# A change to a kernel

A Trainium2 kernel in raw Bass. Each change is traced through the code before it is run; then its result is given, and at the end why.

## The inputs

From the reference program:

~~~python
D_MODEL = 2048
BATCH = 1
SEQ = 256
DEPTH = 1
CHUNK = 64
HEAD_DIM = 128
SWA_Q_HEADS = 8
SWA_KV_HEADS = 2
WINDOW = 128
WINDOW_CHUNKS = WINDOW // CHUNK
SB_HEADS = 8
SB_BLOCK = 128
DN_HEADS = 8
DN_CONV = 4
SWA_Q_W = SWA_Q_HEADS * HEAD_DIM
SWA_KV_W = SWA_KV_HEADS * HEAD_DIM
SB_W = SB_HEADS * HEAD_DIM
DN_W = DN_HEADS * HEAD_DIM
IN_WIDTHS = (SWA_Q_W, SWA_KV_W, SWA_KV_W,
             SB_W, SB_W, SB_W,
             3 * DN_W, DN_HEADS, DN_HEADS, DN_W,
             D_MODEL, D_MODEL, D_MODEL)
N_IN = sum(IN_WIDTHS)
N_GROUPS = 4
EXPERTS_PER_GROUP = 8
N_EXPERTS = N_GROUPS * EXPERTS_PER_GROUP
TOP_K = 2
D_EXPERT = 512
MOE_BLOCK = 128
PLE_DIM = 256
kernel_name = "hybrid_swa_stickbreak_gdn_hiermoe"
~~~

The reference program's inputs, by name, type and shape:

~~~text
x: float32 [1, 256, 2048]
p: float32 [1, 1, 256, 256]
mix_norm: float32 [1, 2048]
w_in: float32 [1, 2048, 14864]
swa_q_norm: float32 [1, 128]
swa_k_norm: float32 [1, 128]
swa_sinks: float32 [1, 8]
sb_q_norm: float32 [1, 128]
sb_k_norm: float32 [1, 128]
dn_conv: float32 [1, 4, 3072]
dn_a_log: float32 [1, 8]
dn_dt_bias: float32 [1, 8]
dn_out_norm: float32 [1, 128]
w_branch_a: float32 [1, 1024, 2048]
w_branch_b: float32 [1, 1024, 2048]
w_branch_c: float32 [1, 1024, 2048]
w_out: float32 [1, 2048, 2048]
ffn_norm: float32 [1, 2048]
w_group: float32 [1, 2048, 4]
b_group: float32 [1, 4]
w_router: float32 [1, 2048, 32]
b_router: float32 [1, 32]
w_e_gate: float32 [1, 32, 2048, 512]
w_e_up: float32 [1, 32, 2048, 512]
w_e_down: float32 [1, 32, 512, 2048]
ple_norm: float32 [1, 2048]
w_ple_gate: float32 [1, 2048, 2048]
w_ple_proj: float32 [1, 256, 2048]
~~~

## The kernel

This version passes the check below. Parts that the changes do not touch are left out, as marked.

~~~python
import concourse.bass as bass
from concourse import mybir
from contextlib import ExitStack
F32 = mybir.dt.float32
F32R = mybir.dt.float32r
I32 = mybir.dt.int32
ALU = mybir.AluOpType
ACT = mybir.ActivationFunctionType
AX = mybir.AxisListType
ds = bass.ds
P = 128
D = 2048
KT = D // P
S = 256
TT = S // P
CH = 64
NCH = S // CH
NH = 8
SWQ, SWK, SWV = 0, 1024, 1280
SBQ, SBK, SBV = 1536, 2560, 3584
DNQ, DNK, DNV, DNAB, DNZ = 4608, 5632, 6656, 7680, 7696
GATE = 8720
N_IN = GATE + 3 * D
NE, NG, EPG = 32, 4, 8
DE = 512
WIN = 32
NSLOT = 2 * S
PLE = 256
HS = P ** -0.5
EPS = 1e-6
# ... lines 31 to 37 stand in the diff
def gate_units(i):
    return range(4) if i == 0 else range(6 * i - 2, 6 * i + 2)
def branch_units(i):
    return range(6 * i + 8, 6 * i + 10) if i < 11 else range(70, 72)
def out_units(n):
    return range(NG_U + 4 * n, NG_U + 4 * n + 4)
FIRST = 17
# ... lines 45 to 49 left out
def hybrid_trunk(nc, x, p, mix_norm, w_in, swa_q_norm, swa_k_norm, swa_sinks, sb_q_norm, sb_k_norm, dn_conv,
                 dn_a_log, dn_dt_bias, dn_out_norm, w_branch_a, w_branch_b, w_branch_c, w_out, ffn_norm, w_group,
                 b_group, w_router, b_router, w_e_gate, w_e_up, w_e_down, ple_norm, w_ple_gate, w_ple_proj, out):
    ctx = ExitStack()
    with ctx:
        def sb(name, shape, dt=F32):
            return ctx.enter_context(nc.sbuf_tensor(name, shape, dt))
        sems = {}
# ... lines 58 to 67 stand in the diff
        for b in PL_PIECE:
            base[f"plfull{b}"] = (f"mfull{b}", 16 * (NE // 2 if b < 2 else NE))
        def sem(name):
            name = base.get(name, (name, 0))[0]
            if name not in sems:
                sems[name] = ctx.enter_context(nc.semaphore(name))
            return sems[name]
        def event(name, n):
            name, before = base.get(name, (name, 0))
            return sem(name), n + before
# ... lines 78 to 80 left out
        x_tok = sb("x_tok", [P, TT, D])
        xnT_at = -(-nc.sbuf_base // 32) * 32
        xnT = sb("xnT", [P, KT, S])
# ... lines 84 to 90 left out
        slot = [ring[:, 2048 * s:2048 * s + 2048].rearrange("p (t n) -> p t n", t=KT) for s in range(8)]
# ... lines 92 to 99 left out
        sq_sb, r_sb, qk_sb, qk_dn, vt_sw, sq_dn, r_dn = (tmp(512) for _ in range(7))
        am, smx = tmp(384), tmp(384)
        r_sw = tmp(256)
        za, sp = tmp(384), tmp(384)
        sq_sw, q_sw, decT, attnT, vb = (tmp(256) for _ in range(5))
        pT = tmp(384)
# ... lines 106 to 111 left out
        abw, abT = r_dn.rearrange("p (t n) -> p t n", t=KT), r_sw
        v_sb = v_sb.rearrange("p (t n) -> p t n", t=TT)
        vt_sw = vt_sw.rearrange("p (g n) -> p g n", g=2)
        raw_sb = sb("raw_sb", [P, 2, S])
        raw_dn = sb("raw_dn", [P, 3, 3 + S])
        kT_sw = sb("kT_sw", [P, 2, S])
        hs = sb("hs", [P, F_CONV])
        hc = sb("hc", [P, NF - F_CONV])
        sm = sb("sm", [P, 16])
        up_odd = sb("up_odd", [P, 4096])
        head = sb("head", [P, NF, NH])
        gt = q_sw[:, 0:128].rearrange("p (i n) -> p i n", i=8)
        rows = sb("rows", [1, 64])
        rb = sb("rb", [P, 64])
        gains = sb("gains", [P, 8])
        ng, ngf, ngp, ngr = (sb(n, [P, KT]) for n in ("ng", "ngf", "ngp", "ngr"))
        rs2 = sb("rs2", [P, 8])
        convw = sb("convw", [P, 24, 4])
# ... lines 130 to 138 left out
        wr = sb("wr", [P, KT, NG + NE])
# ... lines 140 to 154 left out
        xw = tail[:, 0:512].rearrange("p (t s) -> p t s", t=KT)
# ... lines 156 to 160 left out
        h_tok = hp[:, :].rearrange("p (t k c) -> p t k c", t=TT, k=KT)
        h_rows = hp[:, :].rearrange("p (t n) -> p t n", t=TT)
        x_n = hp[:, :].rearrange("p (t n) -> p t n", t=TT)
        dump = mo[:, 4096:6144]
        unit_slot = [ring[:, 2048 * i:2048 * i + 2048].rearrange("p (t n) -> p t n", t=4) for i in range(PAIRS)]
        assert xnT_at == x_tok_at + 4 * KT * S
        xhl = nc.alloc_sbuf_tensor_at("xhl", [P, 2, KT, S], F32R, offset=x_tok_at)
        xh, xl = xhl[:, 0], xhl[:, 1]
        wh = [nc.alloc_sbuf_tensor_at(f"wh{p}", [P, KT, P], F32R, offset=ring_at + 8192 * (PAIRS + p)) for p in range(PAIRS)]
        wl = [nc.alloc_sbuf_tensor_at(f"wl{p}", [P, KT, P], F32R, offset=ring_at + 8192 * p) for p in range(PAIRS)]
        x3h = nc.alloc_sbuf_tensor_at("x3h", [P, KT, S], F32R, offset=mo_at + 4 * 4096)
        x3l = nc.alloc_sbuf_tensor_at("x3l", [P, KT, S], F32R, offset=xnT_at)
        plh = [nc.alloc_sbuf_tensor_at(f"plh{i}", [P, 8, 512], F32R, offset=o) for i, o in enumerate((hp_at, ring_at + 16384 * 2))]
        pll = [nc.alloc_sbuf_tensor_at(f"pll{i}", [P, 8, 512], F32R, offset=ring_at + 16384 * PL_PIECE[i]) for i in range(4)]
        x_parts = [xhl[:, i].bitcast(F32) for i in range(2)]
        uh, ul = ([w[:].rearrange("p t n -> p (t n)").rearrange("p (k n) -> p k n", k=4) for w in ws] for ws in (wh, wl))
        oh = nc.alloc_sbuf_tensor_at("oh", [P, 3, NH, S], F32R, offset=ring_at + 4 * 16384)
        ol = nc.alloc_sbuf_tensor_at("ol", [P, 3, NH, S], F32R, offset=mo_at + 4 * 4096)
        mh = nc.alloc_sbuf_tensor_at("mh", [P, KT, S], F32R, offset=mo_at)
        ml = nc.alloc_sbuf_tensor_at("ml", [P, KT, S], F32R, offset=hp_at)
# ... lines 181 to 193 left out
        bank = [ctx.enter_context(nc.psum_tensor(f"bank{i}", [P, 512], F32)) for i in range(8)]
# ... lines 195 to 207 left out
        wpg_v = w_ple_gate.rearrange("a (t p) n -> p (a t) n", p=P)
        wpp_v = w_ple_proj.rearrange("a (t p) n -> p (a t) n", p=P)
        out_v = out.rearrange("a (t p) n -> p (a t) n", p=P)
        def tile_cols(s, h):
            return (DNQ, DNK, DNV, SBV, SBQ, SBK, DNZ, SWQ)[s] + h * P
        ctx.enter_context(nc.allow_non_contiguous_dma(reason="small parameters by partition"))
        block = ctx.enter_context(nc.Block())
# ... lines 215 to 221 stand in the diff
            sp.wait_ge(*event("ab_zero", 1))
            small = [(abw[:, :, 0:16], w_in_v[:, :, DNAB:DNAB + 16]),
                     (rows[0:1, 0:8], dn_dt_bias), (rows[0:1, 8:16], dn_a_log), (rows[0:1, 16:24], swa_sinks),
                     (rows[0:1, 24:28], b_group), (rows[0:1, 28:60], b_router),
                     (gains[:, 0:1], swa_q_norm.rearrange("a p -> p a")),
# ... lines 227 to 243 stand in the diff
                for s in range(8):
                    sp.wait_ge(*event("tile_mm", 8 * h + s + 1))
                    sp.dma_start(slot[s % PAIRS], w_in_v[:, :, ds(tile_cols(s, 1) + (h - 1) * P, P)])\
                        .then_inc(sem(f"full{s % PAIRS}"), 16)
            def unit_load(u):
                if u < PAIRS:
                    sp.wait_ge(*event("tile_mm", 8 * NH + u + 1))
                else:
                    sp.wait_ge(*event("unit_mm", u - PAIRS + 1))
                if u >= NG_U:
                    n, k = (u - NG_U) // 4, 4 * ((u - NG_U) % 4)
                    of = w_out_v[:, k:k + 4, 512 * n:512 * n + 512]
                else:
                    for i in range(12):
                        n, b = i // 3, i % 3
                        if u in gate_units(i):
                            k = 4 * (u - gate_units(i)[0])
                            of = w_in_v[:, k:k + 4, GATE + b * D + 512 * n:GATE + b * D + 512 * n + 512]
                        if u in branch_units(i):
                            k = 4 * (u - branch_units(i)[0])
                            of = w_br_v[b][:, k:k + 4, 512 * n:512 * n + 512]
                sp.dma_start(unit_slot[u % PAIRS], of).then_inc(sem(f"ufull{u % PAIRS}"), 16)
# ... lines 266 to 275 left out
            for u in range(NU):
# ... lines 277 to 279 left out
                if u == 74:
# ... lines 281 to 284 left out
                    sp.dma_start(x_tok[:], x.rearrange("a (t p) n -> p (a t) n", p=P)).then_inc(sem("x_in"), 16)
# ... lines 286 to 296 left out
            sp.dma_start(wpp, wpp_v).then_inc(sem("wpp_in"), 16)
# ... lines 298 to 300 left out
            def later_pieces(h, odd, skip_up=False):
                e = 2 * h + odd
                first = isinstance(h, int) and h == 0
                if not first:
                    before = blocks_before(e - 1)
                    for i in range(3):
                        if skip_up and i == 2:
                            continue
                        sp.wait_ge(*event(f"mused{i}", before))
                        expert_piece(i, e, odd).then_inc(sem(f"mfull{i + 6 * odd}"), 16)
                before = blocks_before(e)
                if first:
                    sp.wait_ge(*event("mused2", before))
                    expert_piece(2, e + 1).then_inc(sem("mfull2"), 16)
                for i in range(3, 6):
                    sp.wait_ge(*event(f"mused{i}" if i < 5 else "y_mm", before))
# ... lines 317 to 323 left out
            before = blocks_before(NE - 1)
            blocks = before + sp.value_load(jobs[0:1, 0, NE - 1:NE], min_val=0, max_val=7) + 1
            for u in range(NPL):
                if u < 4:
                    sp.wait_ge(*event(f"mused{PL_PIECE[u]}", before if u < 2 else blocks))
# ... lines 329 to 332 left out
            for n in range(4):
                for t in range(TT):
                    sp.wait_ge(*event("result", 2 * n + t + 1))
                    sp.dma_start(out_v[:, t, n * 512:n * 512 + 512], x_tok[:, t, n * 512:n * 512 + 512])\
# ... lines 337 to 339 left out
        def _(pool):
            sel_ = pool.affine_select
            pool.iota(ioi, pattern=[[1, NSLOT + WIN]], base=0, channel_multiplier=0)
# ... lines 343 to 349 left out
            pool.drain()
            pool.tensor_copy(iota[:], ioi).then_inc(sem("iota"), 1)
            sel_(out=ident[:], in_=ident[:], compare_op=ALU.not_equal, fill=1.0, base=0, pattern=[[-1, P]],
                 channel_multiplier=1).then_inc(sem("ident"), 1)
            sel_(out=negL[:], in_=nones[:], compare_op=ALU.is_ge, fill=0.0, base=0, pattern=[[-1, P]], channel_multiplier=1)
            sel_(out=upper[:], in_=ones[:], compare_op=ALU.is_gt, fill=0.0, base=0, pattern=[[1, P]], channel_multiplier=-1)
            for b in (0, 2):
                sel_(out=capsb[:, b, :], in_=capsb[:, b, :], compare_op=ALU.is_gt, fill=-BIG, base=0,
                     pattern=[[1, P]], channel_multiplier=-1)
            sel_(out=capdn, in_=capdn, compare_op=ALU.is_ge, fill=-BIG, base=0, pattern=[[1, P]], channel_multiplier=-1)
            sel_(out=nmask, in_=nones[:], compare_op=ALU.is_gt, fill=0.0, base=0, pattern=[[1, P]], channel_multiplier=-1)
            sel_(out=cumc, in_=ones[:], compare_op=ALU.is_ge, fill=0.0, base=0, pattern=[[1, P]], channel_multiplier=-1)
            sel_(out=sufc, in_=ones[:], compare_op=ALU.is_gt, fill=0.0, base=0, pattern=[[-1, P]], channel_multiplier=1)
            pool.drain()
            pool.memset(masksw[CH:P, 1, CH:P], -BIG)
            pool.drain()
            pool.memset(masksw[0:CH, 0, CH:P], -BIG)
            pool.memset(masksw[0:CH, 2, CH:P], -BIG)
            pool.drain()
            pool.memset(masksw[:, 1, 0:CH], -BIG)
            pool.tensor_scalar(desc[:, 0:NG], iota[:, 0:NG], -1.0, float(NG), ALU.mult, ALU.add)
            pool.tensor_scalar(desc[:, NG:NG + NE], iota[:, 0:NE], -1.0, float(NE), ALU.mult, ALU.add)
            pool.tensor_scalar(thr[:], iota[0:NE, 0:8], float(WIN), float(WIN), ALU.mult, ALU.add)
            pool.drain().then_inc(sem("consts"), 1)
            def lo(p, t):
                pool.wait_ge(*event("w_hi", t + 1))
                pool.tensor_tensor(wl[p][:], slot[p], wh[p][:], ALU.subtract).then_inc(sem("w_lo"), 1)
            for k in range(0, KT, 4):
                pool.wait_ge(*event("x_hi", k // 4 + 1))
                pool.tensor_tensor(xl[:, k:k + 4, 0:P], xnT[:, k:k + 4, 0:P], xh[:, k:k + 4, 0:P], ALU.subtract)\
                    .then_inc(sem("x_lo0"), 1)
            lo(1, 1)
            def lo_pieces(p, t):
                pool.wait_ge(*event("w_hi", t + 1))
                for k in range(0, KT, 4):
                    i = pool.tensor_tensor(wl[p][:, k:k + 4, :], slot[p][:, k:k + 4, :], wh[p][:, k:k + 4, :], ALU.subtract)
                i.then_inc(sem("w_lo"), 1)
# ... lines 387 to 394 left out
            pool.memset(ysb, 0.0)
            pool.drain().then_inc(sem("y"), 1)
        @block.tensor
        def _(pe):
            mm = pe.matmul
            pe.wait_ge(*event("ident", 1))
            def transposes(src, ready, evac, base):
# ... lines 402 to 408 stand in the diff
                        m = pe.transpose(bank[2 + i % 4][:, j * P:j * P + P], src(t, k + j), ident[:])
                    m.then_inc(sem(evac + "_in"), 1)
            transposes(lambda t, k: x_n[:, t, k * P:k * P + P], "x_n", "xnT", 0)
            def tile(to, p, t, lo, part=0, parts=1, hold=None):
                steps = [(w_, x_, k) for w_, x_ in ((wh[p], xh), (wh[p], xl), (wl[p], xh)) for k in range(KT)]
                n = len(steps) // parts
                if part == 0:
# ... lines 416 to 433 stand in the diff
            tile(bank[1][:, S:2 * S], 3, 3, ("v_lo", 3)).then_inc(sem("tile_mm"), 1)
            pe.wait_ge(*event("small_in", 16 * SMALL))
            pe.wait_ge(*event("consts", 1))
            mm(bank[6][:, 0:60], ones[0:1, :], rows[0:1, 0:60], start=True, stop=True).then_inc(sem("rows_bc"), 1)
            for k0 in range(0, KT, 4):
                for i, x_ in enumerate(x_parts):
                    for j in range(4):
                        m = mm(bank[7][32 * j:32 * j + 32, 0:S], abw[:, k0 + j, :], x_[:, k0 + j, :], start=(k0 + i == 0),
                               stop=(k0 == KT - 4 and i == 1))
            m.then_inc(sem("abT"), 1)
            pe.wait_ge(*event("v_raw", 1))
# ... lines 445 to 448 left out
            def wide(h, q, hold=None):
                s = q // 4
                p, to = s % PAIRS, bank[s % 2]
                if q % 4 == 0:
                    if not (isinstance(h, int) and 8 * h + s < 2):
                        pe.wait_ge(*event("raw", 8 * h + s - 1))
                    pe.wait_ge(*event("w_hi", 8 * h + s + PRO + 1))
                for i in range(*PIECES[q % 4]):
                    if i == KT:
                        pe.wait_ge(*(event("v_lo", 4 * h + s // 2 + 4) if s % 2 == 0 else event("w_lo", 4 * h + s // 2 + 2)))
                    if hold and i == PIECES[q % 4][1] - 1:
                        hold()
                    if i < KT:
                        m = mm(to[:].rearrange("p (a n) -> p a n", a=2), wh[p][:, i, :], xhl[:, :, i, :], start=(i == 0), stop=False,
                               skip_group_check=True)
                    else:
                        m = mm(to[:, 0:S], wl[p][:, i - KT, :], xh[:, i - KT, :], start=False, stop=(i == 2 * KT - 1),
                               skip_group_check=True)
                if q % 4 == 3:
                    m.then_inc(sem("tile_mm"), 1)
            def mix(m, n, dense):
# ... lines 470 to 488 left out
                mm(bank[3][:, 0:S], kk[:, 0:P], qk_sb[:, 0:S], start=True, stop=False, skip_group_check=True)
                mm(bank[3][:, S:S + P], kk[:, P:S], qk_sb[:, P:S], start=False, stop=False, skip_group_check=True)\
# ... lines 491 to 507 left out
                kT = kT_sw[:, ds(m // 4, 1), :].rearrange("p a s -> p (a s)")
# ... lines 509 to 526 left out
                for r in range(6):
                    dense(13 + r, lambda: (pe.wait_ge(*event("dn_round", 6 * n - 5 + r)),
                                           pe.wait_ge(*event("dn_roundp", 6 * n - 5 + r))))
                    for t in range(TT):
                        for i, rows_ in enumerate(BLOCKS):
                            if r < 5:
                                w_ = powT[rows_, t, 0, :] if r else nT[rows_, t, CH * i:CH * i + CH]
# ... lines 534 to 549 left out
                    if r == 1:
# ... lines 551 to 553 left out
                        mm(bank[2][:, S + P:2 * S], v_sb[:, 1, :], am[:, S:3 * P], start=False, stop=True,
                           skip_group_check=True).then_inc(sem("sb_av"), 1)
# ... lines 556 to 592 left out
            pe.wait_ge(*event("kT_sw", 1))
            wide(0, 0)
            pe.wait_ge(*event("abT_sb", 1))
            pe.wait_ge(*event("rb", 1))
# ... lines 597 to 615 left out
            def unit(u, to, hi, lo, k0, first, last, a=0, b=24, hold=None):
                p = u % PAIRS
                steps = [(x_, w_, t, k) for x_, w_ in ((hi, uh), (lo, uh), (hi, ul)) for t in range(TT) for k in range(4)]
                if a == 0:
                    pe.wait_ge(*event("u_hi", u + 1))
                for j in range(a, b):
                    x_, w_, t, k = steps[j]
                    if j == 16 and u == 1:
                        pe.wait_ge(*event("w_lo", 4 * NH + 2))
# ... lines 625 to 628 left out
                    m = mm(to[t][:], x_(k0 + k, t), w_[p][:, k, :], start=(first and j < 8 and k == 0),
# ... lines 630 to 633 left out
            def gate_unit(i, j, a=0, b=24, hold=None):
                unit(gate_units(i)[j], bank[2 * (i % 2):2 * (i % 2) + 2], lambda k, t: xh[:, k, tok(t)],
                     lambda k, t: xl[:, k, tok(t)], 4 * j, j == 0, j == 3, a, b, hold)
# ... lines 637 to 679 left out
            def x1_transposes(n):
                for t in range(TT):
                    pe.wait_ge(*event("x1", 2 * n + t + 1))
                    if n:
                        pe.wait_ge(*event("x1T", 2 * n - 1 + t))
                    for j in range(4):
                        m = pe.transpose(bank[4 + t][:, j * P:j * P + P], x_tok[:, t, (4 * n + j) * P:(4 * n + j) * P + P], ident[:])
# ... lines 687 to 692 stand in the diff
                if n == 2:
                    m.then_inc(sem("lT_mm"), 1)
                else:
                    m.then_inc(sem("lT_part"), 1)
            for n in range(4):
                pe.wait_ge(*event("gsig", 22 + 2 * n if n < 2 else 24))
                if n >= 2:
# ... lines 700 to 725 left out
            pe.wait_ge(*event("chosen", 1))
# ... lines 727 to 729 left out
            mm(bank[7][:, 0:32], upper[:], O[:, 0, :], start=True, stop=False, skip_group_check=True)
            mm(bank[7][:, 32:64], upper[:], O[:, 1, :], start=False, stop=False, skip_group_check=True)
            mm(bank[7][:, 32:64], ones[:], O[:, 0, :], start=False, stop=False, skip_group_check=True)
            pe.wait_ge(*event("windows", 1))
            for t in range(TT):
                m = mm(bank[7][:, t * 32:t * 32 + 32], cntb, upper[0:NE, 0:NE], start=False, stop=(t == 1),
                       skip_group_check=True)
# ... lines 737 to 816 left out
            pe.wait_ge(*event("wpp_in", 16))
# ... lines 818 to 836 left out
            def chunk_T(i):
                t, j = i // 4, i % 4
                pe.wait_ge(*event("x2_last", i + 1))
                for k in range(4):
                    m = pe.transpose(bank[CHUNK_BANK[i]][:, k * P:k * P + P],
                                     x_tok[:, t, (4 * j + k) * P:(4 * j + k) * P + P], ident[:])
                m.then_inc(sem("x3T_in"), 1)
            def ple_mm(u, t, product, ks=range(8), first=False, last=False):
                x_, w_ = ((x3h, plh[u % 2]), (x3l, plh[u % 2]), (x3h, pll[u % 4]))[product]
                for k in ks:
                    m = mm(bank[ACC_BANK[u // 2] + t][:], x_[:, 8 * (u % 2) + k, t * P:t * P + P], w_[:, k, :],
# ... lines 848 to 894 left out
        def _(act):
            def f(out, in_, func, **kw):
                return act.activation(out, in_, func, **kw)
            def load_exp_ln():
                act.add_instruction(mybir.InstLoadActFuncSet(act_func_set_id=EXP_LN_SET, name=nc.get_next_instruction_name(),
                                                             engine=mybir.EngineType.Activation))
            def inverse_root(to, of, scale):
                f(to, of, ACT.Ln, scale=scale, bias=epsb[:, 0:1])
                act.drain()
                return f(to, to, ACT.Exp, scale=-0.5)
# ... lines 905 to 914 stand in the diff
                f(wh[p][:], slot[p], ACT.Copy).then_inc(sem("w_hi"), 1)
            def x_hi(t):
                for k in range(0, KT, 4):
# ... lines 918 to 925 stand in the diff
            act.wait_ge(*event("tile_mm", 2))
            f(sq_sb, bank[0][:], ACT.Square).then_inc(sem("ksw_sq"), 1)
            act.wait_ge(*event("ksw_ss", 1))
            inverse_root(r_sb, bank[2][:], 1.0 / P).then_inc(sem("ksw_rt"), 1)
            act.wait_ge(*event("tile_mm", 4))
            f(sq_dn, bank[1][:], ACT.Copy).then_inc(sem("v_raw"), 1)
            hi(0, 0)
            act.wait_ge(*event("abT", 1))
            f(abT, bank[7][:, 0:S], ACT.Copy).then_inc(sem("abT_sb"), 1)
            act.wait_ge(*event("vT", 1))
            f(vt_sw, bank[3][:].rearrange("p (g n) -> p g n", g=2), ACT.Copy).then_inc(sem("vt_sw"), 1)
            hi(0, 1)
            act.wait_ge(*event("ab_v", 1))
            f(gt[:, 1, :], gt[:, 0, :], ACT.Abs)
            f(gt[:, 3, 0:8], rb[:, 8:16], ACT.Exp)
            f(gt[:, 5, :].rearrange("p (t h) -> p t h", t=TT), ab_psum[:, :, 8:16], ACT.Exp, scale=-1.0)
            act.drain()
            f(gt[:, 1, :], gt[:, 1, :], ACT.Exp, scale=-1.0)
            act.drain()
            f(gt[:, 1, :], gt[:, 1, :], ACT.Ln, bias=1.0).then_inc(sem("ab_sp"), 1)
            act.wait_ge(*event("gc_sb", 1))
            f(gt[:, 1, :], gt[:, 6, :], ACT.Exp)
            f(head[:, F_KD:F_KD + 2, :], gt[:, 7, :].rearrange("p (t h) -> p t h", t=TT), ACT.Exp)\
                .then_inc(sem("gc_exp"), 1)
            def decay_rows(i):
                act.wait_ge(*event("diag_mm", i + 1))
                t, hq = i // 4, (i // 2) % 2
                f(Gb[:, 4 * hq:4 * hq + 4, t * P:t * P + P], bank[4][:].rearrange("p (h n) -> p h n", h=4), ACT.Copy)
                act.drain().then_inc(sem("Gb"), 1)
            def mix(n, evac, hi, sigmoid_conv):
                act.drain()
                act.wait_ge(*event("raw", 8 * n - 2))
                f(sq_sb, raw_sb[:, :, :].rearrange("p a s -> p (a s)"), ACT.Square).then_inc(sem("sb_sq"), 1)
                act.wait_ge(*event("dn_silu", n))
                f(sq_dn, cv[:, 0:2 * S], ACT.Square).then_inc(sem("dn_sq"), 1)
                act.wait_ge(*event("raw", 8 * n))
                f(sq_sw, raw_sw, ACT.Square).then_inc(sem("sw_sq"), 1)
                load_exp_ln()
                act.wait_ge(*event("sb_ss", n))
                inverse_root(r_sb, bank[5][:], 1.0 / P).then_inc(sem("sb_rt"), 1)
                evac(0)
                act.wait_ge(*event("head", n))
                act.wait_ge(*event("dn_ss", n))
                inverse_root(r_dn, bank[5][:], 1.0).then_inc(sem("dn_rt"), 1)
                hi(2)
                act.wait_ge(*event("sw_ss", n))
                inverse_root(r_sw, bank[5][:, 0:S], 1.0 / P).then_inc(sem("sw_rt"), 1)
                act.wait_ge(*event("sb_vT", n))
                f(v_sb, bank[2][:, 0:S].rearrange("p (t n) -> p t n", t=TT), ACT.Copy).then_inc(sem("sb_v"), 1)
                hi(3)
# ... lines 976 to 978 left out
                act.drain()
                f(za, za, ACT.Exp, scale=-1.0)
                act.drain()
                f(za, za, ACT.Ln, bias=1.0).then_inc(sem("sb_ln"), 1)
                act.wait_ge(*event("dn_diff", n))
                f(decT, decT, ACT.Exp).then_inc(sem("dn_dec"), 1)
                f(eG, Gb[:, ds(n - 1, 1), P:S].rearrange("p a s -> p (a s)"), ACT.Exp).then_inc(sem("dn_eg"), 1)
                act.wait_ge(*event("dn_kv", n))
                f(kbg, bank[6][:, P:S], ACT.Copy, scale=hs[:, F_BEG + 1:F_BEG + 2])
                f(kdec, bank[6][:, 0:P], ACT.Copy, scale=hs[:, F_KD:F_KD + 1])
                for t in range(TT):
                    i = f(vb[:, t * P:t * P + P], bank[6][:, S + t * P:S + t * P + P], ACT.Copy,
                          scale=hs[:, F_BETA + t:F_BETA + t + 1])
                i.then_inc(sem("dn_kbg"), 1)
                hi(4)
                act.wait_ge(*event("sw_max", n))
                f(smx[:, 0:P], smx[:, 0:P], ACT.Exp, bias=sm[:, 2:3], accum_out=sm[:, 4:5])
                f(smx[:, P:3 * P], smx[:, P:3 * P], ACT.Exp, bias=sm[:, 3:4], accum_out=sm[:, 5:6])
                f(sm[:, 6:8], sm[:, 2:4], ACT.Exp, bias=hs[:, F_SINK:F_SINK + 1]).then_inc(sem("sw_exp"), 1)
                act.wait_ge(*event("sb_amin", n))
                f(am, am, ACT.Exp).then_inc(sem("sb_a"), 1)
# ... lines 1000 to 1002 left out
                f(pm[BLOCKS[1], :, :], nT_psum[BLOCKS[1], :, CH:P], ACT.Copy).then_inc(sem("dn_roundp"), 1)
                f(n21[BLOCKS[1], :, :], nT_psum[BLOCKS[1], :, 0:CH], ACT.Copy).then_inc(sem("dn_n21"), 1)
                act.wait_ge(*event("sw_prT", n))
                f(pT, bank[4][:, 0:384], ACT.Copy).then_inc(sem("sw_pT"), 1)
                hi(5)
                for r in range(5):
                    act.wait_ge(*event("dn_sqr", 6 * n - 5 + r))
                    f(pm[BLOCKS[0], :, :], pm_psum[BLOCKS[1], :, :], ACT.Copy)
                    f(pm[BLOCKS[1], :, :], pm_psum[BLOCKS[0], :, :], ACT.Copy).then_inc(sem("dn_roundp"), 1)
# ... lines 1012 to 1026 left out
                f(yt[0:CH, :, :, :], yt_psum, ACT.Copy).then_inc(sem("dn_yt"), 1)
                evac(4)
                act.wait_ge(*event("dn_w", n))
                f(nwT, bank[7][:, 0:P], ACT.Copy, scale=-1.0).then_inc(sem("dn_nw"), 1)
# ... lines 1031 to 1036 left out
                f(sq_dn[:, 0:S], bank[4][:, 0:S], ACT.Square).then_inc(sem("dn_osq"), 1)
# ... lines 1038 to 1040 left out
                inverse_root(r_dn[:, 0:S], bank[5][:, 0:S], 1.0 / P).then_inc(sem("dn_ort"), 1)
            def conv_sig(n):
                act.wait_ge(*event("dn_conv", n))
# ... lines 1044 to 1050 left out
            with act.Fori(1, NH) as h:
                mix(h, lambda s: None, lambda s: hi(h, s), lambda: conv_sig(h + 1))
            def unit_hi(u):
                act.wait_ge(*event(f"ufull{u % PAIRS}", 16 * (u // PAIRS + 1)))
                f(uh[u % PAIRS], unit_slot[u % PAIRS], ACT.Copy).then_inc(sem("u_hi"), 1)
# ... lines 1056 to 1061 left out
            def merged_hi(n):
                for t in range(TT):
                    act.wait_ge(*event("mT_in", 2 * n + t + 1))
                    f(mh[:, 4 * n:4 * n + 4, t * P:t * P + P], bank[6 + t][:].rearrange("p (k n) -> p k n", k=4), ACT.Copy)\
                        .then_inc(sem("mT_hi"), 1)
            def x1_squares(n):
                for t in range(TT):
                    act.wait_ge(*event("x1", 2 * n + t + 1))
                    f(ysb, x_tok[:, t, n * 512:n * 512 + 512], ACT.Square,
                      accum_out=sm[:, 4 * t + n:4 * t + n + 1])
                    act.drain()
            def o_hi(b):
                f(oh[:, b, :, :], outs[:, b, :, :], ACT.Copy).then_inc(sem("o_hi"), 1)
            mix(NH, lambda s: o_hi(s - 4) if s in (4, 5) else None, unit_hi, lambda: sig(0))
            unit_hi(10)
            act.wait_ge(*event("head", NH + 1))
# ... lines 1078 to 1090 left out
            f(lT, bank[6][0:NG + NE, 0:S], ACT.Copy).then_inc(sem("lT"), 1)
            x1_squares(3)
            for t in range(TT):
                f(sm[:, 8 + 4 * t:12 + 4 * t], sm[:, 4 * t:4 * t + 4], ACT.Copy, accum_out=rs2[:, t:t + 1])
            act.drain()
            inverse_root(rs2[:, 4:6], rs2[:, 0:2], 1.0 / D).then_inc(sem("x1_rms"), 1)
            act.drain()
            for t in range(TT):
                f(h_tok[:, t, :, :], x_tok[:, t, :].rearrange("p (c k) -> p k c", k=KT), ACT.Copy,
                  scale=rs2[:, 4 + t:5 + t]).then_inc(sem("h_tok"), 1)
            act.wait_ge(*event("maxes", 1))
            f(rsm[:, 8, :], rsm[:, 7, :], ACT.Exp)
            for t in range(TT):
                f(lg[:, t, 0:NG], lg[:, t, 0:NG], ACT.Exp, bias=rsm[:, 6, t:t + 1], accum_out=rsm[:, 9, t:t + 1])
            act.drain().then_inc(sem("gexps"), 1)
            def window(v):
# ... lines 1107 to 1109 left out
                f(swT, bank[2][:, 0:S].rearrange("p (t n) -> p t n", t=TT), ACT.Copy).then_inc(sem("swT"), 1)
                act.wait_ge(*event("hT_mm", v))
                f(hT, bank[2][:, S:S + P], ACT.Copy).then_inc(sem("hidT"), 1)
                act.wait_ge(*event("y_mm", v))
                f(ysb, bank[3][:], ACT.Copy).then_inc(sem("y"), 1)
# ... lines 1115 to 1117 left out
                w0 = act.value_load(jobs[0:1, 1, ds(e, 1)], min_val=0, max_val=64)
                with act.Fori(0, more + 1) as w:
                    window(w0 + w + 1)
            def chunk_hi(i):
                t, j = i // 4, i % 4
                act.wait_ge(*event("x3T_in", i + 1))
                f(x3h[:, 4 * j:4 * j + 4, t * P:t * P + P], bank[CHUNK_BANK[i]][:].rearrange("p (k n) -> p k n", k=4), ACT.Copy)\
# ... lines 1125 to 1130 stand in the diff
                        act.wait_ge(*event("plh_used", u - 1))
                        act.wait_ge(*event("p_lo", u - 1))
                for k in range(4 * half, 4 * half + 4):
                    i = f(plh[u % 2][:, k, :], pl_slot[u % 4][:, k, :], ACT.Copy,
                          scale=ngp[:, 8 * (u % 2) + k:8 * (u % 2) + k + 1])
                i.then_inc(sem("p_hi"), 1)
            chunk_hi(0)
# ... lines 1138 to 1149 left out
            for t in range(TT):
                f(dump3, x_tok[:, t, :], ACT.Square, accum_out=rs2[:, t:t + 1])
                act.drain()
            inverse_root(rs2[:, 4:6], rs2[:, 0:2], 1.0 / D)
            act.drain()
            for q in range(4, 8):
                ple_hi(q)
            for n in range(4):
                for t in range(TT):
# ... lines 1159 to 1161 left out
                    f(pe_e[t], bank[ACC_BANK[n] + t][:], ACT.Sigmoid, scale=rs2[:, 4 + t:5 + t]).then_inc(sem("ple_sig"), 1)
# ... lines 1163 to 1165 left out
        def _(dve):
            tt, ts, stt = dve.tensor_tensor, dve.tensor_scalar, dve.scalar_tensor_tensor
            def nxt():
                dve.drain()
            dve.memset(epsb[:], EPS).then_inc(sem("eps"), 1)
            dve.memset(raw_dn[:, :, 0:3], 0.0)
            dve.wait_ge(*event("ident", 1))
            dve.tensor_tensor(ab_sel[:], ident[:, 0:16], ident[:, 32:48], ALU.add)
            dve.drain()
# ... lines 1175 to 1192 stand in the diff
            def lo(p, t):
                dve.wait_ge(*event("w_hi", t + 1))
                tt(wl[p][:], slot[p], wh[p][:], ALU.subtract).then_inc(sem("v_lo"), 1)
            lo(0, 0)
# ... lines 1197 to 1205 stand in the diff
            dve.tensor_copy(rb[:, 0:60], bank[6][:, 0:60]).then_inc(sem("rb"), 1)
            nxt()
            dve.tensor_copy(head[:, F_SINK, :], rb[:, 16:24])
            dve.wait_ge(*event("ksw_rt", 1))
            stt(kT_sw[:].rearrange("p g s -> p (g s)"), bank[0][:], gains[:, 1:2], r_sb, ALU.mult, ALU.mult)\
                .then_inc(sem("kT_sw"), 1)
            lo(0, 4)
# ... lines 1213 to 1215 left out
            tt(g_(0), ab_psum[:, :, 0:8], bc(rb[:, 0:8].unsqueeze(1), [P, TT, 8]), ALU.add).then_inc(sem("ab_v"), 1)
            dve.wait_ge(*event("ab_sp", 1))
            stt(g_(2), g_(0), 0.0, g_(1), ALU.max, ALU.add)
            ts(gt[:, 5, :], gt[:, 5, :], 1.0, None, ALU.add)
            nxt()
            stt(g_(4), g_(2), -1.0, bc(gt[:, 3, 0:8].unsqueeze(1), [P, TT, 8]), ALU.mult, ALU.mult).then_inc(sem("g"), 1)
            dve.reciprocal(head[:, F_BETA:F_BETA + 2, :], g_(5))
            dve.wait_ge(*event("gc", 1))
            dve.tensor_copy(gt[:, 6:8, :].rearrange("p i n -> p (i n)"), bank[7][:, 0:32]).then_inc(sem("gc_sb"), 1)
            nxt()
            ts(head[:, F_NGC:F_NGC + 2, :], g_(6), -1.0, None, ALU.mult)
            dve.wait_ge(*event("gc_exp", 1))
            tt(head[:, F_BEG:F_BEG + 2, :], g_(1), head[:, F_BETA:F_BETA + 2, :], ALU.mult)
            def add_halves(s, h):
                to = (raw_dn[:, 0, 3:], raw_dn[:, 1, 3:], raw_dn[:, 2, 3:], raw_v, raw_sb[:, 0, :], raw_sb[:, 1, :],
                      raw_z, raw_sw)[s]
                dve.wait_ge(*event("tile_mm", 8 * h + s + PRO + 1))
                dve.tensor_reduce(to, bank[s % 2][:].rearrange("p (a n) -> p n a", a=2), AX.X, ALU.add).then_inc(sem("raw"), 1)
            def diag(i):
                t, hq, kind = i // 4, (i // 2) % 2, i % 2
                src = g_(6) if kind == 0 else head[:, F_BETA:F_BETA + 2, :]
# ... lines 1237 to 1263 left out
            dve.wait_ge(*event("vt_sw", 1))
            dve.drain().then_inc(sem("head"), 1)
            def tap(j, n):
                if j == 0:
                    dve.wait_ge(*event("raw", 8 * n - 5))
                    dve.tensor_copy(hc[:], head[:, F_CONV:NF, ds(n - 1, 1)].rearrange("p f a -> p (f a)"))
                nxt()
                for part in range(3):
                    o, w = cv[:, part * S:part * S + S], hc[:, 4 * part + j:4 * part + j + 1]
                    if j == 0:
                        ts(o, raw_dn[:, part, 0:S], w, None, ALU.mult)
                    else:
                        i = stt(o, raw_dn[:, part, j:j + S], w, o, ALU.mult, ALU.add)
                if j == 3:
                    i.then_inc(sem("dn_conv"), 1)
# ... lines 1279 to 1281 left out
            def mix(n, next_tap, next_silu, lo, evac):
                one = ds(n - 1, 1)
                dve.drain()
# ... lines 1285 to 1302 left out
                stt(q_sw, raw_sw, gains[:, 6:7], r_sw, ALU.mult, ALU.mult).then_inc(sem("sw_q"), 1)
                dve.wait_ge(*event("sb_ln", n))
                stt(sp, bank[3][:, 0:384], 0.0, za, ALU.max, ALU.add)
# ... lines 1306 to 1311 left out
                tt(smx, bank[4][:, 0:384], masksw[:].rearrange("p b n -> p (b n)"), ALU.add)
# ... lines 1313 to 1316 left out
                ts(sm[:, 2:4], sm[:, 0:2], hs[:, F_SINK:F_SINK + 1], -1.0, ALU.max, ALU.mult).then_inc(sem("sw_max"), 1)
# ... lines 1318 to 1325 left out
                for i, rows_ in enumerate(BLOCKS):
                    tt(powT[rows_, :, 1, :], nT[rows_, :, CH * i:CH * i + CH],
                       bc(ident[rows_, CH * i:CH * i + CH].unsqueeze(1), [CH, TT, CH]), ALU.add)
# ... lines 1329 to 1333 left out
                tt(sm[:, 8:10], sm[:, 4:6], sm[:, 6:8], ALU.add)
# ... lines 1335 to 1337 left out
                ts(smx[:, 0:P], smx[:, 0:P], sm[:, 10:11], None, ALU.mult)
                ts(smx[:, P:3 * P], smx[:, P:3 * P], sm[:, 11:12], None, ALU.mult).then_inc(sem("sw_pr"), 1)
                evac(2)
                lo(4)
                for r in range(6):
                    dve.wait_ge(*event("dn_sqr", 6 * n - 5 + r))
                    if r < 5:
                        i = dve.tensor_copy(powT[:, :, 0, :], pow_psum[:, :, 0, :])
                        if r:
                            i = tt(powT[:, :, 1, :], pow_psum[:, :, 1, :], powT[:, :, 1, :], ALU.add)
                        i.then_inc(sem("dn_round"), 1)
                    else:
                        for j, rows_ in enumerate(BLOCKS):
                            i = tt(inv[rows_, :, CH * j:CH * j + CH], pow_psum[rows_, :, 1, :], powT[rows_, :, 1, :], ALU.add)
# ... lines 1352 to 1372 left out
                evac(6)
                lo(8)
                evac(7)
                dve.wait_ge(*event("dn_ort", n))
                tt(r_dn[:, 0:S], r_dn[:, 0:S], ez, ALU.mult)
                nxt()
                stt(outs[:, 2, one, :].rearrange("p a s -> p (a s)"), bank[4][:, 0:S], gains[:, 4:5], r_dn[:, 0:S],
# ... lines 1380 to 1385 stand in the diff
                if j == 1:
                    lo(2, 10)
                    add_halves(5, 0)
            silu(1)
            add_halves(6, 0)
            add_halves(7, 0)
            lo(0, 12)
# ... lines 1393 to 1402 left out
            def prod(i):
# ... lines 1404 to 1411 left out
                for t in range(TT):
                    if b:
                        tt(macc[t], macc[t], esig[t], ALU.add).then_inc(sem("merging"), 1)
# ... lines 1415 to 1421 left out
            def x1_add(n):
                dve.wait_ge(*event("unit_mm", out_units(n)[3] + 1))
                dve.wait_ge(*event("x_in", 16))
                for t in range(TT):
                    o = x_tok[:, t, n * 512:n * 512 + 512]
                    tt(o, o, bank[2 * (n % 2) + t][:], ALU.add).then_inc(sem("x1"), 1)
# ... lines 1428 to 1456 left out
            dve.wait_ge(*event("x1_rms", 1))
            for t in range(TT):
                stt(lg[:, t, :], bank[7][:, 36 * t:36 * t + 36], rs2[:, 4 + t:5 + t], rb[:, 24:60], ALU.mult, ALU.add)
# ... lines 1460 to 1500 left out
            tt(R(7), R(4), R(2), ALU.subtract).then_inc(sem("maxes"), 1)
            O = rt[:, 6]
            tt(O, oh1, oh2, ALU.add).then_inc(sem("chosen"), 1)
            dve.wait_ge(*event("pT_mm", 1))
            dve.tensor_copy(kT_sw[:].rearrange("p j s -> p (j s)"), bank[0][:]).then_inc(sem("pT"), 1)
# ... lines 1506 to 1512 left out
            ts(nwb, bc(thr[:, 0:1], [NE, P]), 1.0, None, ALU.add).then_inc(sem("windows"), 1)
            dve.wait_ge(*event("gexps", 1))
# ... lines 1515 to 1530 left out
            ts(posw[:, 0:2, :], rt[:, 9], 1.0, None, ALU.subtract).then_inc(sem("hidden"), 1)
# ... lines 1532 to 1534 left out
            ts(jobs[0:1, 0, :], bank[2][0:1, 64:96], 1.0, None, ALU.subtract).then_inc(sem("jobs"), 1)
# ... lines 1536 to 1541 left out
            def add(v, t):
# ... lines 1543 to 1590 left out
            def chunk_add(i):
# ... lines 1592 to 1594 left out
                tt(o, o, bank[CHUNK_BANK[i]][:], ALU.add).then_inc(sem("x2_last"), 1)
            def chunk_lo(i):
                t, j = i // 4, i % 4
                hi = x3h[:, 4 * j:4 * j + 4, t * P:t * P + P]
# ... lines 1599 to 1616 left out
            def result(n):
                for t in range(TT):
# ... lines 1619 to 1622 left out
                    tt(x_tok[:, t, c], x_tok[:, t, c], pe_e[t], ALU.add).then_inc(sem("result"), 1)
# ... lines 1624 to 1648 left out
~~~

## The check

Each version is built for the chip and then run in the instruction-level simulator with its race detector on. The run must end, and the outputs must be finite and agree with the reference within bounds. A version can fail by a data race, a semaphore race, a deadlock, NaN or inf, wrong values, a read of memory that it has not written, or a refusal by the build. The simulator fills memory that was never written with NaN and refuses most reads of bytes that still belong to an earlier tile.

## Change 1, to the kernel above

~~~diff
--- before.py
+++ after.py
@@ -31,7 +31,7 @@
 BIG = 1e30
 F_NGC, F_BETA, F_BEG, F_KD, F_SINK, F_CONV = 0, 2, 4, 6, 8, 9
 NF = 21
-SMALL = 20
+SMALL, LATE = 11, 9
 EXP_LN_SET = 6
 PAIRS, PRO = 4, 4
 NG_U, NU = 72, 88
@@ -58,10 +58,10 @@
         base = {name: (group, i) for group, names in (
             ("pool_step", ("ab_zero", "iota", "ident", "consts")),
             ("pe_step", ("ksw_ss", "rows_bc", "abT", "vT", "ab_tok", "gc", "lT_mm", "logits", "pT_mm", "counts", "places", "slots")),
-            ("act_step", ("x_rms0", "x_rms", "ksw_sq", "ksw_rt", "v_raw", "abT_sb", "vt_sw", "ab_sp", "gc_exp", "x1_rms", "gexps")),
-            ("dve_step", ("eps", "rb", "kT_sw", "ab_v", "g", "gc_sb", "maxes", "chosen", "pT", "windows",
+            ("act_step", ("x_squares0", "x_rms0", "x_squares1", "x_rms", "x_n1", "ksw_sq", "ksw_rt", "v_raw", "abT_sb", "vt_sw", "ab_sp", "gc_exp", "x1_rms", "gexps")),
+            ("dve_step", ("eps", "x_bias0", "x_n0", "x_bias1", "w_hi0", "rb", "kT_sw", "ab_v", "g", "gc_sb", "maxes", "chosen", "pT", "windows",
                           "jobs"))) for i, name in enumerate(names)}
-        base.update(x3T_in=("xnT_in", 8))
+        base.update(x3T_in=("xnT_in", 8), late_in=("x_in0", 32))
         for b in range(PAIRS):
             base[f"ufull{b}"] = (f"full{b}", 16 * (1 + 2 * NH))
         base["u_hi"], base["u_lo"] = ("w_hi", PRO + 8 * NH), ("v_lo", 4 * NH + 2)
@@ -215,7 +215,9 @@
         @block.sync
         def _(sp):
             for t in range(TT):
-                sp.dma_start(x_tok[:, t, :], x.rearrange("a (t p) n -> p (a t) n", p=P)[:, t, :]).then_inc(sem(f"x_in{t}"), 16)
+                for c in range(0, D, D // 2):
+                    sp.dma_start(x_tok[:, t, c:c + D // 2], x.rearrange("a (t p) n -> p (a t) n", p=P)[:, t, c:c + D // 2])\
+                      .then_inc(sem(f"x_in{t}"), 16)
             sp.dma_start(ng[:], mix_norm.rearrange("a (t p) -> p (a t)", p=P)).then_inc(sem("ng_in"), 16)
             for s, c in enumerate((SWK, SWK + P, SWV, SWV + P)):
                 sp.dma_start(slot[s], w_in_v[:, :, c:c + P]).then_inc(sem(f"full{s}"), 16)
@@ -227,17 +229,19 @@
                      (gains[:, 1:2], swa_k_norm.rearrange("a p -> p a")),
                      (gains[:, 2:3], sb_q_norm.rearrange("a p -> p a")),
                      (gains[:, 3:4], sb_k_norm.rearrange("a p -> p a")),
-                     (gains[:, 4:5], dn_out_norm.rearrange("a p -> p a")),
-                     (ngf[:], ffn_norm.rearrange("a (p t) -> p (a t)", p=P)),
+                     (gains[:, 4:5], dn_out_norm.rearrange("a p -> p a"))]
+            late = [(ngf[:], ffn_norm.rearrange("a (p t) -> p (a t)", p=P)),
                      (ngp[:], ple_norm.rearrange("a (t p) -> p (a t)", p=P)),
                      (ngr[:], ffn_norm.rearrange("a (t p) -> p (a t)", p=P)),
                      (wr[:, :, 0:4], w_group.rearrange("a (t p) n -> p (a t) n", p=P)),
                      (wr[:, :, 4:36], w_router.rearrange("a (t p) n -> p (a t) n", p=P))]
-            small += [(convw[:, :, j:j + 1], dn_conv[:, j, :].rearrange("a (c p) -> p c a", p=P)) for j in range(4)]
+            convs = [(convw[:, :, j:j + 1], dn_conv[:, j, :].rearrange("a (c p) -> p c a", p=P)) for j in range(4)]
             for i, (to, of) in enumerate(small):
                 sp.dma_start(to, of).then_inc(sem("small_in"), 16)
-            assert len(small) == SMALL
+            assert len(small) == SMALL and len(convs + late) == LATE
             for s in range(8):
+                for to, of in (convs if s == 2 else late if s == 4 else []):
+                    sp.dma_start(to, of).then_inc(sem("late_in"), 16)
                 sp.wait_ge(*event("tile_mm", s + 1))
                 sp.dma_start(slot[s % PAIRS], w_in_v[:, :, ds(tile_cols(s, 0), P)]).then_inc(sem(f"full{s % PAIRS}"), 16)
             with sp.Fori(1, NH) as h:
@@ -402,7 +406,7 @@
                 for i in range(8):
                     t, k = i // 4, 4 * (i % 4)
                     if i % 4 == 0:
-                        pe.wait_ge(*event(ready, base // 4 + t + 1))
+                        pe.wait_ge(*event(f"{ready}{t}", 1))
                     if i >= 4:
                         pe.wait_ge(*event(evac, base + i - 3))
                     for j in range(4):
@@ -416,18 +420,30 @@
                     pe.wait_ge(*event("w_hi", t + 1))
                 for i in range(part * n, part * n + n):
                     w_, x_, k = steps[i]
-                    if parts == 1 and i == KT:
-                        pe.wait_ge(*event("x_lo0", 4))
-                        pe.wait_ge(*event("x_lo1", 4))
                     if i == 2 * KT:
                         pe.wait_ge(*event(*lo))
                     if hold and i == part * n + n - 1:
                         hold()
                     m = mm(to, w_[:, k, :], x_[:, k, :], start=(i == 0), stop=(i == len(steps) - 1))
                 return m
-            pe.wait_ge(*event("x_hi", 8))
-            for g in range(2):
-                tile(bank[0][:, g * S:g * S + S], g, g, ("w_lo" if g else "v_lo", 1)).then_inc(sem("tile_mm"), 1)
+            def key_pass(g, w_, x_, part, ready=()):
+                for k in range(KT):
+                    if k % 4 == 0:
+                        for name, before in ready:
+                            pe.wait_ge(*event(name, before + k // 4 + 1))
+                    m = mm(bank[0][:, g * S:g * S + S], w_[:, k, :], x_[:, k, :], start=(g + part + k == 0),
+                           stop=(part == 2 and k == KT - 1), skip_group_check=True)
+                return m
+            pe.wait_ge(*event("w_hi0", 1))
+            key_pass(0, wh[0], xh, 0, (("x_hi", 4),))
+            key_pass(0, wh[0], xl, 1, (("x_lo0", 0), ("x_lo1", 0)))
+            pe.wait_ge(*event("w_hi", 2))
+            key_pass(1, wh[1], xh, 0)
+            pe.wait_ge(*event("v_lo", 1))
+            key_pass(0, wl[0], xh, 2).then_inc(sem("tile_mm"), 1)
+            key_pass(1, wh[1], xl, 1)
+            pe.wait_ge(*event("w_lo", 1))
+            key_pass(1, wl[1], xh, 2).then_inc(sem("tile_mm"), 1)
             tile(bank[1][:, 0:S], 2, 2, ("v_lo", 2)).then_inc(sem("tile_mm"), 1)
             pe.wait_ge(*event("ksw_sq", 1))
             mm(bank[2][:], ones[:], sq_sb, start=True, stop=True).then_inc(sem("ksw_ss"), 1)
@@ -687,6 +703,8 @@
                     m.then_inc(sem("x1T_in"), 1)
             def part_logits(n):
                 pe.wait_ge(*event("x1T", 2 * n + 2))
+                if n == 0:
+                    pe.wait_ge(*event("late_in", 16 * LATE))
                 for k in range(4):
                     m = mm(bank[6][0:NG + NE, 0:S], wr[:, 4 * n + k, :], x1T[n % 2][:, k, :], start=(n + k == 0),
                            stop=(n == 2 and k == 3))
@@ -905,10 +923,18 @@
             load_exp_ln()
             act.wait_ge(*event("eps", 1))
             for t in range(TT):
-                act.wait_ge(*event(f"x_in{t}", 16))
-                f(dump, x_tok[:, t, :], ACT.Square, accum_out=rs2[:, t:t + 1])
+                for i, c in enumerate(range(0, D, D // 2)):
+                    act.wait_ge(*event(f"x_in{t}", 16 * i + 16))
+                    f(dump[:, c:c + D // 2], x_tok[:, t, c:c + D // 2], ACT.Square, accum_out=rs2[:, 2 * i + t:2 * i + t + 1])
+                    d = act.drain()
+                    if i == 0:
+                        d.then_inc(sem(f"x_squares{t}"), 1)
+                act.wait_ge(*event(f"x_bias{t}", 1))
+                f(rs2[:, 4 + t:5 + t], rs2[:, 2 + t:3 + t], ACT.Ln, scale=1.0 / D, bias=rs2[:, 6 + t:7 + t])
                 act.drain()
-                inverse_root(rs2[:, 4 + t:5 + t], rs2[:, t:t + 1], 1.0 / D).then_inc(sem("x_rms" if t else "x_rms0"), 1)
+                f(rs2[:, 4 + t:5 + t], rs2[:, 4 + t:5 + t], ACT.Exp, scale=-0.5).then_inc(sem("x_rms" if t else "x_rms0"), 1)
+            act.drain()
+            f(x_n[:, 1, :], x_tok[:, 1, :], ACT.Copy, scale=rs2[:, 5:6]).then_inc(sem("x_n1"), 1)
             def hi(h, s):
                 p, before = s % PAIRS, 0 if isinstance(h, int) and h < 0 else 1 + 2 * h + s // PAIRS
                 act.wait_ge(*event(f"full{p}", 16 * (before + 1)))
@@ -918,8 +944,9 @@
                     act.wait_ge(*event("xnT", 4 * t + k // 4 + 1))
                     f(xh[:, k:k + 4, t * P:t * P + P], xnT[:, k:k + 4, t * P:t * P + P], ACT.Copy).then_inc(sem("x_hi"), 1)
             x_hi(0)
-            hi(-1, 0)
             x_hi(1)
+            act.wait_ge(*event("w_hi0", 1))
+            act.drain().then_inc(sem("w_hi"), 1)
             hi(-1, 1)
             hi(-1, 2)
             hi(-1, 3)
@@ -1125,6 +1152,8 @@
                     .then_inc(sem("x3_hi"), 1)
             def ple_hi(q):
                 u, half = q // 2, q % 2
+                if q == 0:
+                    act.wait_ge(*event("late_in", 16 * LATE))
                 if half == 0:
                     act.wait_ge(*event(f"plfull{PL_PIECE[u % 4]}", 16 * (u // 4 + 1)))
                     if u >= 2:
@@ -1175,18 +1204,21 @@
             dve.tensor_tensor(ab_sel[:], ab_sel[:], ident[:, 64:80], ALU.add)
             dve.drain()
             dve.tensor_tensor(ab_sel[:], ab_sel[:], ident[:, 96:112], ALU.add)
-            def x_norm(t):
-                dve.wait_ge(*event("x_rms" if t else "x_rms0", 1))
-                ts(x_n[:, t, :], x_tok[:, t, :], rs2[:, 4 + t:5 + t], None, ALU.mult).then_inc(sem("x_n"), 1)
-            x_norm(0)
+            def x_bias(t):
+                dve.wait_ge(*event(f"x_squares{t}", 1))
+                ts(rs2[:, 6 + t:7 + t], rs2[:, t:t + 1], 1.0 / D, EPS, ALU.mult, ALU.add).then_inc(sem(f"x_bias{t}"), 1)
+            x_bias(0)
+            dve.wait_ge(*event("x_rms0", 1))
+            ts(x_n[:, 0, :], x_tok[:, 0, :], rs2[:, 4:5], None, ALU.mult).then_inc(sem("x_n0"), 1)
+            x_bias(1)
             dve.wait_ge(*event("ng_in", 16))
             for i in range(8):
                 t, k = i // 4, 4 * (i % 4)
-                if i == 2:
-                    x_norm(1)
                 dve.wait_ge(*event("xnT_in", i + 1))
                 tt(xnT[:, k:k + 4, t * P:t * P + P], bank[2 + i % 4][:].rearrange("p (k n) -> p k n", k=4),
                    bc(ng[:, k:k + 4].unsqueeze(2), [P, 4, P]), ALU.mult).then_inc(sem("xnT"), 1)
+            dve.wait_ge(*event("full0", 16))
+            dve.tensor_copy(wh[0][:], slot[0]).then_inc(sem("w_hi0"), 1)
             for k in range(0, KT, 4):
                 dve.wait_ge(*event("x_hi", 5 + k // 4))
                 tt(xl[:, k:k + 4, P:S], xnT[:, k:k + 4, P:S], xh[:, k:k + 4, P:S], ALU.subtract).then_inc(sem("x_lo1"), 1)
@@ -1197,9 +1229,6 @@
             lo(2, 2)
             lo(3, 3)
             dve.wait_ge(*event("small_in", 16 * SMALL))
-            for part in range(3):
-                c = F_CONV + 4 * part
-                dve.tensor_copy(head[:, c:c + 4, :], convw[:, 8 * part:8 * part + 8, :].rearrange("p h j -> p j h"))
             ts(gains[:, 5:6], gains[:, 2:3], HS, None, ALU.mult)
             ts(gains[:, 6:7], gains[:, 0:1], HS, None, ALU.mult)
             dve.wait_ge(*event("rows_bc", 1))
@@ -1380,6 +1409,11 @@
                     ALU.mult, ALU.mult).then_inc(sem("head"), 1)
                 lo(9)
             dve.memset(inv[BLOCKS[1], :, 0:CH], 0.0)
+            dve.wait_ge(*event("late_in", 16 * LATE))
+            for part in range(3):
+                c = F_CONV + 4 * part
+                dve.tensor_copy(head[:, c:c + 4, :], convw[:, 8 * part:8 * part + 8, :].rearrange("p h j -> p j h"))
+            nxt()
             add_halves(4, 0)
             for j in range(4):
                 tap(j, 1)
~~~

### Trace

1. Hunks in order.
   - Constants: `SMALL, LATE = 11, 9`.
   - Step names: `x_squares0/1` and `x_n1` join `act_step`; `x_bias0/1`, `x_n0` and `w_hi0` join `dve_step`; `late_in` maps to `x_in0` plus 32.
   - Sync: x is loaded as two column halves per token tile, both on `x_in{t}`; nine small loads move to `late_in`, issued at s == 2 and s == 4.
   - PE: transposes wait on `x_n{t}`; the `x_lo` waits leave `tile`; `key_pass` fills bank 0 in interleaved passes; `part_logits(0)` waits for `late_in`.
   - ACT: squares per half into `rs2`, Ln with a bias column, `x_n[:, 1]` written here; `hi(-1, 0)` becomes a wait and a drain; `ple_hi(0)` waits for `late_in`.
   - DVE: `x_bias`, `x_n0`, the copy into `wh[0]`; the convw copy moves to before `add_halves(4, 0)`.

2. Counts. `small` holds abw, three rows (dt_bias, a_log, sinks), b_group, b_router and five gains: 6 + 5 = 11. `late` has 5 and `convs` 4, total 9. Both halves of the assert hold.

3. Step bases. ACT issues x_squares0, x_rms0, x_squares1, x_rms, x_n1, then ksw_sq, the order of the tuple. DVE issues eps, x_bias0, x_n0, x_bias1, w_hi0, rb, also in order. PE's `f"{ready}{t}"` gives x_n0 (dve_step 3) and x_n1 (act_step 5). Each name waits for its own increment.

4. The x halves. For t = 0, SP issues columns 0:1024 and then 1024:2048, each `.then_inc(sem(f"x_in{t}"), 16)`, with no wait between. ACT does `act.wait_ge(*event(f"x_in{t}", 16 * i + 16))`: 16 for i = 0, then 32. Can 16 be reached by something other than the first DMA's sixteen increments? The slowest dim of each side is 128 partitions, so k = 16 and each of 16 engines posts +1 per DMA. The Trainium skill's page "DMA: Bandwidth & Descriptors" says two DMAs in flight sharing one semaphore let a threshold pass early, since the later DMA's engine completions fill the count. It also says completion is not FIFO per issuing engine. Example: engines 0 to 7 finish both DMAs, giving 8 + 8 = 16, while engines 8 to 15 have landed neither. ACT then squares `x_tok[:, 0, 0:1024]` with partitions 64 to 127 unwritten. Nothing else orders that read: ACT's preceding wait is `eps`, a DVE memset. The same holds for t = 1 on `x_in1`. The wait for 32 is the total and is sound, but comes after the first read.

5. Was that present before? The old code had one DMA of 16 on `x_in0` and one on `x_in1`, each waited in full. `small_in` is waited only at its total, 16 * 11. The `full{s}` reloads are issued only after `tile_mm` shows the previous use over. So the intermediate threshold is new.

6. Does `late_in` on `x_in0` add another ambiguity? The first late DMA goes out after SP waits for tile_mm 2, downstream of both ACT waits on `x_in0`, so those are already past. The three readers wait for 32 + 144 = 176, the full total. That sharing closes.

7. Statistics. t = 0: sums in rs2 columns 0 and 2, bias in 6, result in 4. t = 1: 1, 3, 7, 5. `x_bias` yields sum0/D + EPS and Ln adds sum1/D, so the mean square is complete. The drain before each `x_squares` increment publishes the accumulator, and the second half's drain precedes Ln. The drain before the x_n1 copy covers Exp. Values are right if the data landed.

8. Aliasing of x_tok. `xhl` starts at `x_tok_at`, so xh covers the 16 KiB of x_tok and xl covers xnT. `x_hi(0)` at k = 8 writes bytes of `x_tok[:, 1]`, having waited only for xnT 3. The remaining reader, the x_n1 copy, is earlier on ACT, whose queue is strict FIFO by the Trainium skill's ScalarE and PSUM pages, and its reads stream ahead of the later write. The DVE reader of tile 0 finishes before x_n0, which precedes xnT 1. Closes.

9. `wh[0]`. DVE waits for full0 16 and copies slot 0. ACT waits for w_hi0, drains and increments w_hi to 1; `hi(-1, 1)` gives 2, so later counts are unchanged. `lo(0, 0)` waits for w_hi 1 and subtracts in place over slot 0. DVE's copy needs only xnT work, while ACT's x_hi(1) needs xnT 8, which DVE has issued before it: no cycle.

10. `key_pass`. The first pass waits for x_hi 5 to 8, covering both token tiles; the xl pass waits for x_lo0 and x_lo1 1 to 4. Only g = part = k = 0 starts. That clears the written bits over bank 0, so group 1's first write to columns 256:512 overwrites and later passes add. Group 0's later passes never clear group 1. tile_mm 1 follows the wl[0] pass, the last use of slot 0, and both wh[0] passes before it; tile_mm 2 follows wl[1]. `tile(…, 2, 2, …)` comes after the xl passes on PE, so dropping its waits loses no order.

11. Late readers. DVE waits for 176 before copying convw and does `nxt()` before `tap(0, 1)`. SP reaches the last late issue after tile_mm 4, which is prologue work, so DVE's wait can be met. The PE and ACT readers shown wait too. Uses of ngf and ngr lie in omitted lines and are not judged.

12. Weighing. Arithmetic, PSUM bits, aliasing and progress all close. What remains is step 4: `x_in0 >= 16` and `x_in1 >= 16` can each be met by a mixture of two unordered DMAs, on the first instructions of ACT. It stands in the program on every schedule and carries an early x_tok read with it. The forecast is a semaphore race reported on the x_in waits; the residual doubt is whether the detector treats two DMAs of one queue as ordered.

Verdict before the run: it fails with a semaphore race (chance of passing: 24 in 100).

### Result

The version failed with a semaphore race.

~~~text
SemaphoreRace: Activation (I-6801) waits for semaphore $100 x_in0 >= 16, which can be met by SP (I-73) (incremented it to 16) and also by SP (I-74) (incremented it to 32): on hardware the wait may pass after either.
~~~

## Trying a fix

Step 4 found this. I-73 and I-74 are the two halves of token tile 0 on `x_in0`; Activation's I-6801 is the wait for 16. `x_in1` has the same slip. Each half needs its own count; names whose only uses come much later can lend theirs.

~~~diff
--- before.py
+++ after.py
@@ -62,5 +62,5 @@
             ("dve_step", ("eps", "x_bias0", "x_n0", "x_bias1", "w_hi0", "rb", "kT_sw", "ab_v", "g", "gc_sb", "maxes", "chosen", "pT", "windows",
                           "jobs"))) for i, name in enumerate(names)}
-        base.update(x3T_in=("xnT_in", 8), late_in=("x_in0", 32))
+        base.update(x3T_in=("xnT_in", 8), late_in=("x_in0", 16), x_in=("x_half0", 16), wpp_in=("x_half1", 16))
         for b in range(PAIRS):
             base[f"ufull{b}"] = (f"full{b}", 16 * (1 + 2 * NH))
@@ -218,5 +218,5 @@
                 for c in range(0, D, D // 2):
                     sp.dma_start(x_tok[:, t, c:c + D // 2], x.rearrange("a (t p) n -> p (a t) n", p=P)[:, t, c:c + D // 2])\
-                      .then_inc(sem(f"x_in{t}"), 16)
+                      .then_inc(sem(f"x_half{t}" if c else f"x_in{t}"), 16)
             sp.dma_start(ng[:], mix_norm.rearrange("a (t p) -> p (a t)", p=P)).then_inc(sem("ng_in"), 16)
             for s, c in enumerate((SWK, SWK + P, SWV, SWV + P)):
@@ -925,5 +925,5 @@
             for t in range(TT):
                 for i, c in enumerate(range(0, D, D // 2)):
-                    act.wait_ge(*event(f"x_in{t}", 16 * i + 16))
+                    act.wait_ge(*event(f"x_half{t}" if i else f"x_in{t}", 16))
                     f(dump[:, c:c + D // 2], x_tok[:, t, c:c + D // 2], ACT.Square, accum_out=rs2[:, 2 * i + t:2 * i + t + 1])
                     d = act.drain()
~~~

Each early wait for 16 now counts one DMA. The later `x_in` and `wpp_in` loads continue `x_half0` and `x_half1` from 16, long after ACT's waits, and `late_in` totals 160 on `x_in0`; no semaphore is added. The risk is a fault that the first message hid, in the PSUM passes, the aliasing of `x_tok` or an omitted reader of a late load. The printed order supports passing. Chance of passing: 77 in 100.

The patched version failed with a data race.

~~~text
RaceCondition: Single-core race (core 0)
WRITE(xhl_49) without proper synchronization with prior op READ(x_tok) which is Activation instruction #9, but this WRITE is only synchronized with Activation instructions through #8.
Prior Instruction I-6821 : ACT Activation out=[dt.float32@hp_set+2048:[[4096, 128], [1, 2048]]] in=[dt.float32@x_tok_set+2048:[[4096, 128], [1, 2048]], 0, dt.float32@rs2_set+5:[[8, 128], [1, 1]], 0] func=ActivationFunctionType.Copy  update:S[act_step]++1
Current Instruction I-6827 : ACT Activation wait:S[xnT]>=3 out=[dt.float32r@xhl_49_set+2048:[[8192, 128], [256, 4], [1, 128]]] in=[dt.float32@xnT_set+2048:[[4096, 128], [256, 4], [1, 128]], 0, 1, 0] func=ActivationFunctionType.Copy  update:S[x_hi]++1
~~~

### A second try, on top of the first

The first fault is gone; another that it hid now shows. I-6821, Activation instruction #9, is the new `x_n1` copy, reading from `x_tok_set+2048`, the start of `x_tok[:, 1, :]`. I-6827 is `x_hi(0)` at k = 8: `xhl` starts at `x_tok_at`, and 8 times 256 is the same offset 2048. Its `xnT >= 3` covers only token tile 0's transposes, so Activation is known complete through #8, the instructions before the drain ahead of the copy. Step 8 relied on queue order, which the check does not accept. The change moved this read from DVE to ACT without a drain after it. A repair must complete the copy before the first `xh` write over its bytes; a drain ahead of `x_hi(0)` covers all its pieces.

~~~diff
--- before.py
+++ after.py
@@ -944,4 +944,5 @@
                     act.wait_ge(*event("xnT", 4 * t + k // 4 + 1))
                     f(xh[:, k:k + 4, t * P:t * P + P], xnT[:, k:k + 4, t * P:t * P + P], ACT.Copy).then_inc(sem("x_hi"), 1)
+            act.drain()
             x_hi(0)
             x_hi(1)
~~~

The drain completes the `x_n1` read of `x_tok[:, 1, :]` before any `xh` write, in the manner the earlier ACT drains already establish. It waits for nothing outside ACT, so it adds no cycle, and no count changes. The remaining risk is a further hidden race: the interleaved bank 0 groups, the DVE copy into `wh[0]`, or a late-loaded gain used in omitted lines. The printed waits cover the first two, so passing is likely. Chance of passing: 78 in 100.

The patched version passed the check.

Each half now has its own wait for 16, and the final run confirms the patch with its added drain; it was not run on a chip. Both faults are cured and the split stays. The drain also puts the k = 0 and 4 pieces, which do not touch the bytes that the `x_n1` copy reads, after that copy's completion. "names whose only uses come much later" was partly a guess: left-out lines could hold other uses. "The printed order supports passing" in the first try was wrong: the printed lines already held the `x_n1` read with no drain after it.

## Why change 1 failed

A threshold on a shared semaphore proves one DMA only if every increment that the wait does not count is ordered after the wait or after the increments that it counts. The check requires this, and the Trainium skill's DMA page supports it: up to 16 engines post +1 each, and completion is not FIFO per issuing engine. On a chip, Square could sum bytes of `x_tok` not yet landed and give a wrong norm (not run). The old kernel had one DMA per `x_in{t}`, waited in full.

The second rule comes from the race detector: issue order on Activation does not count as completion of an earlier activation's read, so a later activation that only writes the same bytes needs a drain or a wait between. Before the change DVE read tile 1 in `x_norm(1)`, ahead of the `xnT` increment for i = 2, and the k = 8 write waited for that increment. Whether a chip would meet this second fault is not shown.

The trace in hindsight. The forecast was right: step 4 decided it, and step 5 correctly finds one full-count DMA per semaphore before. Recounting 11 + 9 loads, 32 + 144 = 176, the step positions 3 and 5, and the `x_hi` thresholds 5 to 8 agrees with the code.

Step 8 found the overlap of `xh` with `x_tok[:, 1]` and the right threshold, but "Closes" was wrong for the check. Strict FIFO comes from the PSUM page; naming the ScalarE page beside it in step 8 was a slip. It orders the queue; that "its reads stream ahead of the later write" was an assumption. Step 12's "aliasing" closing falls with it. The result also settles step 12's doubt: the increments of two DMAs of one queue, issued with no wait between, do not count as ordered.

To carry over. When one load is split into several DMAs, check each wait for a partial total of a semaphore they share: the increments that it does not count must be ordered after the wait or after those that it counts. Otherwise wait for the full total or give each DMA its own semaphore. When a compute instruction's read moves to the engine on which a later compute instruction only writes the same bytes, check for a drain or a wait between the two; for such a pair the check does not accept queue order alone.
